# A change to a kernel

A Trainium2 kernel in raw Bass. Each change is traced through the code before it is run; then its result is given, and at the end why.

## The inputs

From the reference program:

~~~python
D_MODEL = 1024
BATCH = 1
SEQ = 1024
DEPTH = 1
DEC_BATCH = 8
DEC_SEQ = 4
PAST_LEN = 2048
PAGE_SIZE = 128
H_A = 8
DH_A = 64
W_A = H_A * DH_A
Q_BLOCK = 128
H_B = 8
DH_B = 64
W_B = H_B * DH_B
DECAY_LORA = 64
AAA_LORA = 64
GATE_LORA = 128
GN_EPS = 64e-5
N_GROUPS = 4
EXPERTS_PER_GROUP = 8
N_EXPERTS = N_GROUPS * EXPERTS_PER_GROUP
TOP_K_IN_GROUP = 2
D_EXPERT = 256
ROUTE_BLOCK = 256
NORM_EPS = 1e-6
FOX_COLS = 3 * W_A + H_A
RW_COLS = 3 * W_B + DECAY_LORA + AAA_LORA + GATE_LORA
GATE_COLS = 2 * D_MODEL
IN_COLS = FOX_COLS + RW_COLS + GATE_COLS
FOX_SPLITS = (W_A, 2 * W_A, 3 * W_A)
RW_SPLITS = (W_B, 2 * W_B, 3 * W_B, 3 * W_B + DECAY_LORA, 3 * W_B + DECAY_LORA + AAA_LORA)
kernel_name = "fox_rwkv7_hier_moe_step"
~~~

The reference program's inputs, by name, type and shape:

~~~text
x_prompt: float32 [1, 1024, 1024]
x_sample: float32 [8, 4, 1024]
cache_k: float32 [1, 160, 128, 8, 64]
cache_v: float32 [1, 160, 128, 8, 64]
cache_logf: float32 [1, 160, 128, 8]
page_table: int32 [8, 16]
state_wkv: float32 [1, 8, 8, 64, 64]
state_shift: float32 [1, 8, 1792]
norm_mix: float32 [1, 1024]
w_in: float32 [1, 1024, 5384]
b_f: float32 [1, 8]
mu_rw: float32 [1, 1792]
w0: float32 [1, 512]
w2: float32 [1, 64, 512]
a0: float32 [1, 512]
a2: float32 [1, 64, 512]
g2: float32 [1, 128, 512]
k_k: float32 [1, 512]
k_a: float32 [1, 512]
r_k: float32 [1, 8, 64]
lnx_w: float32 [1, 512]
lnx_b: float32 [1, 512]
p_a: float32 [1, 512, 1024]
p_b: float32 [1, 512, 1024]
w_o: float32 [1, 1024, 1024]
norm_ffn: float32 [1, 1024]
w_grp: float32 [1, 1024, 4]
w_exp: float32 [1, 1024, 32]
we_gate: float32 [1, 32, 1024, 256]
we_up: float32 [1, 32, 1024, 256]
we_down: float32 [1, 32, 256, 1024]
norm_final: float32 [1024]
~~~

## The kernel

This version passes the check below. Parts that the changes do not touch are left out, as marked.

~~~python
from contextlib import ExitStack, contextmanager
from itertools import accumulate
import numpy as np
import concourse.bass as bass
from concourse import mybir
P = 128
D = 1024
KD = D // P
SEQ, NB, TS = 1024, 8, 4
NS = NB * TS
NT = SEQ + NS
TT = SEQ // P
NTT = TT + 1
H, DH, W = 8, 64, 512
HP = H // 2
PAST, PAGE = 2048, 128
# ... lines 17 to 19 left out
EARLY = 2
RW = 3 * W + 64 + 64 + 128
FOX = 3 * W + H
# ... lines 23 to 39 stand in the diff
F32, BF16, I32 = mybir.dt.float32, mybir.dt.bfloat16, mybir.dt.int32
ALU, ACT = mybir.AluOpType, mybir.ActivationFunctionType
X = mybir.AxisListType.X
ds = bass.ds
VEC_FIELDS = [("norm_mix", 8), ("norm_ffn", 8), ("mu", 14), ("w0", 4), ("a0", 4), ("k_k", 4), ("k_a", 4),
              ("r_k", 4), ("lnx_w", 4), ("lnx_b", 4), ("b_f", 1)]
VEC_AT, _n = {}, 0
for _name, _k in VEC_FIELDS:
# ... lines 48 to 54 stand in the diff
    head = np.arange(P) // DH
    out["head_ones"] = (head[:, None] == head[None, :]).astype(np.float32)
# ... lines 57 to 70 stand in the diff
    out["own_past"] = np.concatenate([np.where(o, 0.0, NEG) for o in own], 1).astype(np.float32)
    q, tok = np.arange(P) % NS, np.arange(NS)[None, :]
    same = q[:, None] // TS == tok // TS
    out["seq_upper"] = (same & (q[:, None] < tok)).astype(np.float32)
    out["seq_upper_diag"] = (same & (q[:, None] <= tok)).astype(np.float32)
# ... lines 76 to 92 left out
class Steps:
    def __init__(self, sem):
        self.sem, self.n = sem, 0
    def done(self, ins):
# ... lines 97 to 100 left out
    def then(self, eng, ins):
        self.done(ins)
        self.settle(eng)
def build(nc, a, upto=99):
    with ExitStack() as ctx:
# ... lines 106 to 108 left out
        def sem(name):
            if name not in e.sems:
                e.sems[name] = nc.alloc_semaphore(name=name)
            return e.sems[name]
        e.sem = sem
        e.sb = lambda name, shape, dt=F32: ctx.enter_context(nc.sbuf_tensor(name, shape, dt))
        e.steps = {n: Steps(ctx.enter_context(nc.semaphore(f"{n}_steps"))) for n in ("dve", "act", "pool", "pe")}
# ... lines 116 to 120 left out
        e.ones = e.sb("ones", [P, SEQ])
# ... lines 122 to 124 left out
        e.c_rows = nc.dram_tensor("c_rows", (H, SEQ), F32, kind="Internal").ap()
        dram = lambda name, shape, dt=F32: nc.dram_tensor(name, shape, dt, kind="Internal").ap()
        e.CAP = NT
        e.table_d = dram("expert_table", (NE * e.CAP, 4), I32)
# ... lines 129 to 134 stand in the diff
        e.oaT = rows[:, KD * NT:].rearrange("p (k n) -> p k n", k=HP)
        e.x1 = rows[:, 0:NTT * D].rearrange("p (t d) -> p t d", t=NTT)
        e.beside_x1 = rows[:, NTT * D:]
        for n, stage in enumerate(STAGES):
            if n <= upto:
                stage(e)
            if len(e.sems) > 100:
                nc.clear_and_free_semaphores(list(e.sems.values()))
# ... lines 143 to 145 left out
def memory(e):
    with ExitStack() as ctx:
        sb = lambda name, shape, dt=F32: ctx.enter_context(e.nc.sbuf_tensor(name, shape, dt))
        ps = lambda name, shape, dt=F32: ctx.enter_context(e.nc.psum_tensor(name, shape, dt))
# ... lines 150 to 160 left out
BG = 4
CHUNKS = NPG // 2
SLOTS = [x for _g in range(NB // BG) for x in ([("keys", _g, _n) for _n in range(CHUNKS)] + [("first", _g, 0)]
                                              + [("values", _g, _n) for _n in range(CHUNKS)])]
def stage_fox(e):
    nc, a, sem = e.nc, e.a, e.sem
    N3 = NT // 3
    st = e.steps["dve"]
    UNITS_A = [(p, t) for p in range(HP) for t in TILE_ORDER]
    NU = len(UNITS_A)
    vec_loaded, const_loaded, table_loaded = sem("vec_loaded"), sem("const_loaded"), sem("table_loaded")
    x_loaded = [sem(f"x_loaded{k}") for k in range(KD)]
    w_loaded = [sem(f"qk_w_loaded{b}") for b in range(4)]
# ... lines 174 to 178 left out
    made, qk_act, qk_dve = sem("qk_made"), sem("qk_act"), sem("qk_dve")
# ... lines 180 to 197 left out
    with memory(e) as (sb, ps), nc.Block() as block:
# ... lines 199 to 211 left out
        spare = v_tok[:].rearrange("p t n -> p (t n)")
# ... lines 213 to 233 left out
        half = lambda s: slice(64 * s, 64 * s + 64)
# ... lines 235 to 262 left out
        def _(sp):
# ... lines 264 to 277 left out
            def load_page(i):
# ... lines 279 to 281 left out
                src = (a["cache_kT"][ds(n, 1)].squeeze(0) if is_key(i)
# ... lines 283 to 324 left out
        def _(pool):
            pages_of = lambda cache: cache.rearrange("n p h d -> (n p) (h d)") if len(cache.shape) == 4 else cache.rearrange("n p x -> (n p) x")
            rows = a["cache_v"].shape[0] * PAGE
# ... lines 328 to 357 left out
            for x in range(len(SLOTS)):
                kind, g, n = SLOTS[x]
# ... lines 360 to 364 left out
        def _(pe):
# ... lines 366 to 665 left out
        def _(dve):
# ... lines 667 to 680 left out
            dve.tensor_copy(e.identb[:], e.c("ident"))
# ... lines 682 to 702 left out
            for j in range(2, 2 * HP):
                dve.wait_ge(made, j + 1)
                dve.tensor_copy(qk[:, j, 2 * N3:NT], sets[j % 2][:, 2, 0:N3]).then_inc(qk_dve, 1)
                if j == HP:
                    dve.wait_ge(qs_zero, 1)
                    dve.wait_ge(qk_dve, HP)
                    for s in range(2):
                        for p in range(HP):
                            col = (2 * p + s) * TS
# ... lines 712 to 759 left out
            def normalise(u, s):
                n, mine = (UNITS_A[u][1] + 1) * P, stat[:, u % 2, s]
                dve.wait_ge(exped, 2 * u + s + 1)
                st.then(dve, dve.reciprocal(mine[:, 2:3], mine[:, 1:2]))
                dve.tensor_scalar(prob[:, u % 2, s, 0:n], prob[:, u % 2, s, 0:n], mine[:, 2:3], None,
                                  ALU.mult).then_inc(weighed, 1)
# ... lines 766 to 779 left out
            def keep_out(g, y):
                dve.wait_ge(d_turned, 2 * g + y + 1)
                for s in range(2):
                    for j in range(2):
# ... lines 784 to 786 left out
                        ins = dve.tensor_copy(e.oaT[half(s), p, at:at + BG * TS].rearrange("p (b t) -> p b t", b=BG),
# ... lines 788 to 820 left out
            def slot(x):
                kind, g, n = SLOTS[x]
# ... lines 823 to 848 left out
def stage_rwkv_front(e):
    nc, a, sem = e.nc, e.a, e.sem
# ... lines 851 to 856 left out
    e.alpha, e.beta = e.rw[:, 14:18], e.rw[:, 18:22]
    e.rho, e.gamma, e.val = e.u[:, 0:4], e.u[:, 4:8], e.u[:, 8:12]
    e.chunk_decay = rw("chunk_decay", [P, HP, NCH])
    w_loaded = [sem(f"rw_w_loaded{b}") for b in range(2)]
    made, kept = sem("rw_made"), sem("rw_kept")
    loaded, shifted, stored = sem("lora_loaded"), sem("rw_shifted"), sem("shift_stored")
    last_kept = sem("shift_kept")
    tanh_done, sg, sa, gl_done = sem("rw_tanh"), sem("rw_sig_z"), sem("rw_sig_a"), sem("rw_sig_g")
    made_z, made_a, sq_done, made_s = sem("rw_made_z"), sem("rw_made_a"), sem("rw_sq"), sem("rw_made_s")
# ... lines 866 to 874 stand in the diff
        w = sb("rw_w", [P, 2, KD, P])
        lora = sb("lora_w", [P, W])
        old = sb("shift_old", [P, 14, NB])
        last = sb("shift_last", [P, 14, NB + 1])
        t0, t2, t3, t4 = (sb(f"rw_t{n}", [P, NT]) for n in (0, 2, 3, 4))
        t1s = [sb(f"rw_t1_{b}", [P, NT]) for b in range(2)]
        keep = sb("keep", [P, NT], BF16)
        pp = [ps(f"rw_pp{b}", [P, 2, 512]) for b in range(2)]
# ... lines 883 to 888 stand in the diff
            sp.dma_start(w[:, 1], a["w_in"][8 + ORDER[1]]).then_inc(w_loaded[1], 16)
# ... lines 890 to 908 stand in the diff
                if u >= 2:
                    pe.wait_ge(kept, u - 1)
# ... lines 911 to 917 left out
                mm.then_inc(made, 1)
                if u in at_z:
                    p = at_z[u]
                    if p:
                        pe.wait_ge(sum_kept, p)
# ... lines 923 to 925 left out
                    quarter_products(lora[0:64, p * P:(p + 1) * P], e.u[0:64, 12]).then_inc(made_z, 1)
# ... lines 927 to 930 left out
                if u in at_s:
# ... lines 932 to 934 left out
                    quarter_products(e.c("head_ones"), t2[:]).then_inc(made_s, 1)
                if u in at_b:
                    p = at_b[u]
# ... lines 938 to 943 stand in the diff
                n, half = divmod(u, 2)
                act.wait_ge(made, u + 1)
                act.copy(e.u[:, ORDER[n], half * HN:(half + 1) * HN].rearrange("p (c n) -> p c n", c=2),
                         pp[u % 2][:, :, 0:QN]).then_inc(kept, 1)
# ... lines 948 to 950 left out
                if u in at_z:
# ... lines 952 to 954 left out
                    act.wait_ge(made_z, p + 1)
                    act.activation(quarters(t0[:]), banks, ACT.Sigmoid, bias=e.v("w0")[:, p:p + 1]).then_inc(sg, 1)
                if u in at_a:
                    p = at_a[u]
                    if p >= 2:
                        act.wait_ge(pair_done, p - 1)
                    act.wait_ge(made_a, p + 1)
                    act.activation(quarters(t1s[p % 2][:]), banks, ACT.Sigmoid, bias=e.v("a0")[:, p:p + 1]).then_inc(sa, 1)
# ... lines 963 to 965 left out
                    if p:
                        act.wait_ge(pair_done, p)
                    act.wait_ge(shifted, 3 + 2 * p)
                    act.activation(t2[:], e.gamma[:, p], ACT.Square, scale=e.v("k_k")[:, p:p + 1]).then_inc(sq_done, 1)
                if u in at_s:
                    p = at_s[u]
                    act.wait_ge(ss_max, p + 1)
                    act.activation(t2[:], t2[:], ACT.Sqrt).then_inc(rt, 1)
                if u - 2 in at_s:
# ... lines 975 to 977 left out
                    act.activation(t2[:], t3[:], ACT.Exp, scale=-1.0).then_inc(exps, 1)
                    act.activation(t1[:], t1[:], ACT.Exp)
                    act.wait_ge(exps, 2 * p + 1)
                    act.activation(t3[:], t3[:], ACT.Exp).then_inc(exps, 1)
                if u in at_b:
# ... lines 983 to 988 stand in the diff
            st.done(dve.memset(keep[:, 0:SEQ:C], 0.0))
            st.then(dve, dve.memset(keep[:, SEQ:NT:TS], 0.0))
# ... lines 991 to 1007 left out
            spare = e.alpha[:, HP - 1], e.beta[:, HP - 1]
# ... lines 1009 to 1012 left out
            for p in range(HP):
# ... lines 1014 to 1029 left out
                if p:
                    dve.wait_ge(made_b, p)
                dve.scalar_tensor_tensor(t4[:], r, e.v("r_k")[:, p:p + 1], k, ALU.mult, ALU.mult).then_inc(rk_ready, 1)
                dve.tensor_tensor(t1[:, m], t3[:, m], t0[:, m], ALU.subtract).then_inc(cum_ready, 1)
# ... lines 1034 to 1037 left out
                dve.tensor_tensor(k[:, m], k[:, m], t2[:, m], ALU.mult)
                dve.wait_ge(exps, 2 * p + 2)
                dve.tensor_tensor(e.alpha[:, p, m], e.alpha[:, p, m], t1[:, m], ALU.mult)
                dve.tensor_copy(e.chunk_decay[:, p], t3[:, C - 1:SEQ:C])
                dve.tensor_copy(e.sample_decay[:, p], t3[:, SEQ + TS - 1:NT:TS])
# ... lines 1043 to 1076 stand in the diff
        yp, zb = ps("scan_yp", [P, 512]), ps("scan_zb", [P, 512])
        xp, op = ps("scan_xp", [P, 2, HP, C]), ps("scan_op", [P, 2, HP, C])
# ... lines 1079 to 1097 stand in the diff
                j, third = divmod(x, 3)
                row, r = (j if kind == "gate" else 2 * KD + j), n % GATE_RING
                sp.dma_start(e.gate_d[row, :, third * GATE_N:(third + 1) * GATE_N], gate[:, r]).then_inc(gate_stored[r], 16)
                if kind == "gate" and third == 2 and j + 2 < 2 * KD:
                    sp.dma_start(gw[:, j % 2], a["w_in"][24 + j]).then_inc(w_loaded[j % 2], 16)
            sp.wait_ge(q["state_ready"], NCH + 1)
# ... lines 1104 to 1114 stand in the diff
            def units():
                for n, (kind, x) in enumerate(UNITS):
                    after(pe, q["unit_kept"], n - 1)
                    out = gp[n % 2]
                    j, third = divmod(x, 3)
                    at = slice(third * GATE_N, (third + 1) * GATE_N)
                    if kind == "gain":
# ... lines 1122 to 1132 stand in the diff
                        if k == KD - 1:
                            mm.then_inc(q["unit_made"], 1)
                        yield
            steps = units()
            def fill(count):
                for _ in range(count):
                    next(steps, None)
            def each(out, lhsT, rhs, start=True, stop=True):
                for p, hs in heads:
                    mm = pe.matmul(out(p, hs), lhsT(p, hs), rhs(p, hs), start=start, stop=stop)
                return mm
# ... lines 1144 to 1153 stand in the diff
                each(lambda p, hs: flat(g2[hs, p]), lambda p, hs: e.gamma[hs, p, at],
                     lambda p, hs: e.rw[hs, p:p + 15:14, at]).then_inc(q["made_g2"], 1)
# ... lines 1156 to 1176 stand in the diff
                pe.wait_ge(q["kept_g2"], 2 * c + 2)
                pe.wait_ge(q["state_ready"], c + 1)
                for p, hs in heads:
                    pe.matmul(xp[hs, 0, p], e.alpha[hs, p, at], state[hs, p], start=True, stop=False)
                    mm = pe.matmul(xp[hs, 0, p], mt[hs, b, p], vtok[hs, b, p], start=False, stop=True)
# ... lines 1182 to 1188 stand in the diff
                at = slice(c * C, c * C + C)
# ... lines 1190 to 1195 stand in the diff
                mm.then_inc(q["made_s"], 1)
                for p, hs in heads:
                    pe.matmul(op[hs, 0, p], e.rho[hs, p, at], state[hs, p], start=True, stop=False)
                    pe.matmul(op[hs, 0, p], rbt[hs, b, p], un[hs, p], start=False, stop=False)
                    mm = pe.matmul(op[hs, 0, p], rgt[hs, b, p], vtok[hs, b, p], start=False, stop=True)
                mm.then_inc(q["made_o"], 1)
            def turn(c):
                pe.wait_ge(q["gn_out"], c + 1)
                each(lambda p, hs: op[hs, 1, p], lambda p, hs: sqr[hs, p], lambda p, hs: ident[hs, hs]).then_inc(q["o_turned"], 1)
# ... lines 1205 to 1257 stand in the diff
                    after(act, gate_stored[n % GATE_RING], 16 * (n // GATE_RING))
                    act.copy(gate[:, n % GATE_RING], gp[n % 2][:, 0:GATE_N]).then_inc(q["unit_kept"], 1)
                    kept += 1
# ... lines 1261 to 1338 stand in the diff
                dve.reduce_sum(stat[:, 0], op[:, 0], X).then_inc(q["gn_sum"], 1)
                dve.wait_ge(q["gn_sum"], c + 1)
                dve.scalar_tensor_tensor(cent[:], stat[:, 0].unsqueeze(2).to_broadcast([P, HP, C]), -1.0 / DH, op[:, 0],
                                         ALU.mult, ALU.add).then_inc(q["gn_cent"], 1)
                dve.wait_ge(q["gn_cent"], c + 1)
                dve.tensor_tensor(sqr[:], cent[:], cent[:], ALU.mult).then_inc(q["gn_sq"], 1)
                dve.wait_ge(q["gn_sq"], c + 1)
                dve.reduce_sum(stat[:, 1], sqr[:], X).then_inc(q["gn_var"], 1)
            def normalise(c):
                dve.wait_ge(q["gn_root"], c + 1)
                dve.reciprocal(stat[:, 3], stat[:, 2]).then_inc(q["gn_rec"], 1)
                dve.wait_ge(q["gn_rec"], c + 1)
                dve.tensor_tensor(sqr[:], cent[:], stat[:, 3].unsqueeze(2).to_broadcast([P, HP, C]),
                                  ALU.mult).then_inc(q["gn_out"], 1)
            def add_gained(c):
                at = slice(c * C, c * C + C)
                dve.wait_ge(q["o_turned"], c + 1)
                for p in range(HP):
# ... lines 1357 to 1385 stand in the diff
    e.rw_mem.close()
    e.count = e.sb("count", [1, NE + 1], I32)
# ... lines 1388 to 1396 left out
    made, gated, summed, used = sem("mix_made"), sem("mix_gated"), sem("mix_summed"), sem("mix_used")
# ... lines 1398 to 1401 left out
    x_made, xo_kept, x_kept, x_turned, u_ready, l_made = (sem("rs_x_made"), sem("rs_xo_kept"), sem("rs_x_kept"), sem("rs_x_turned"), sem("rs_u_ready"),
# ... lines 1403 to 1407 left out
    NBK, HN = 4, SEQ // 2
    with memory(e) as (sb, ps), nc.Block() as block:
        wa, wb = sb("mix_wa", [P, 2, HP, P]), sb("mix_wb", [P, KD, HP, P])
        gate = sb("mix_gate", [P, 2, NT])
        gain = sb("rs_gain", [P, HP, NT])
        part = sb("mix_part", [P, 2, HN])
        empty = sb("empty", [P, NE * e.CAP // P * 4], I32)
        spare = e.xnT.rearrange("p k n -> p (k n)")
# ... lines 1416 to 1419 left out
        xs, cur, uv, bg = (by_token(x) for x in range(4))
# ... lines 1421 to 1424 left out
        ba, bb, bc = (ps(f"rs_{n}", [P, 512]) for n in ("grams", "xo", "tok"))
# ... lines 1426 to 1435 left out
        def _(sp):
# ... lines 1437 to 1459 left out
        def _(pool):
            pool.memset(empty[:], 1 << 24).then_inc(table_zero, 1)
        @block.tensor
        def _(pe):
            def product(n, weights, src):
# ... lines 1465 to 1474 left out
            ident = e.c("ident")
# ... lines 1476 to 1503 left out
            def lower(i):
                pe.wait_ge(u_ready, 2 * i + 2)
                src = cur if i else xs
# ... lines 1507 to 1514 left out
            def grow(p):
# ... lines 1516 to 1552 left out
        def _(act):
# ... lines 1554 to 1561 left out
        def _(dve):
            def keep_grams():
                mask = lambda name: e.c(name).unsqueeze(1).to_broadcast([P, HP, NS])
# ... lines 1565 to 1590 left out
            def mask_uv():
                dve.wait_ge(u_ready, 8)
                dve.wait_ge(tok_kept, 3)
                for p in range(HP):
                    ins = dve.tensor_tensor(uv_m[:, p], uv[:, p].unsqueeze(1).to_broadcast([P, NB, DH]),
# ... lines 1596 to 1608 left out
            def centre():
                dve.wait_ge(summed_heads, 1)
                st.then(dve, dve.scalar_tensor_tensor(flat(cent), sum_p, -1.0 / DH, flat(oT), ALU.mult, ALU.add))
                dve.tensor_tensor(sq, cent, cent, ALU.mult).then_inc(sq_in, 1)
# ... lines 1613 to 1683 left out
def stage_out_and_route(e):
    nc, a, sem = e.nc, e.a, e.sem
    st = e.steps["dve"]
    x_loaded = [sem(f"xr_loaded{b}") for b in range(3)]
    made, added, sq, std, rstd = sem("wo_made"), sem("x1_added"), sem("x1_sq"), sem("x1_std"), sem("x1_rstd")
# ... lines 1689 to 1694 left out
    kept = lambda name, shape: e.moe_w.enter_context(nc.sbuf_tensor(name, shape, F32))
# ... lines 1696 to 1699 left out
        spare = e.obT[:].rearrange("p h n -> p (h n)")
# ... lines 1701 to 1713 left out
        xp = [ps(f"x1_p{b}", [P, 2, 512]) for b in range(2)]
# ... lines 1715 to 1926 left out
def stage_moe(e):
    nc, a, sem = e.nc, e.a, e.sem
    NW, NG, TILES = 4, NE // 4, NE * R // P
# ... lines 1930 to 1933 left out
    ent_loaded, zero, turned, hT_act, hT_dve = (sem(f"moe_{n}") for n in ("ent_loaded", "zero", "turned", "hT_act", "hT_dve"))
    made_gu, silu, acted, a_turned, aT_ready = (sem(f"moe_{n}") for n in ("made_gu", "silu", "acted", "a_turned", "aT_ready"))
    made_y, y_act, y_dve = sem("moe_made_y"), sem("moe_y_act"), sem("moe_y_dve")
# ... lines 1937 to 1939 left out
        NL = NW - EARLY
# ... lines 1941 to 1951 left out
        hp, yp = ps("moe_hp", [P, 2, 512]), ps("moe_yp", [P, 2, 512])
        gu = [ps(f"moe_gu{b}", [P, 512]) for b in range(2)]
        ap = ps("moe_ap", [P, 512])
        half = KD // 2
        def after(eng, s, v):
            if v > 0:
                eng.wait_ge(s, v)
# ... lines 1959 to 2186 left out
    nc, a, sem = e.nc, e.a, e.sem
# ... lines 2188 to 2195 left out
        gain, junk = sb("gain", [P, D]), sb("f_junk", [P, D])
# ... lines 2197 to 2261 left out
        src = f[{"mu": "mu_rw"}.get(name, name)].reshape(-1)
        at = VEC_AT[name][0]
# ... lines 2264 to 2319 left out
~~~

## The check

Each version is built for the chip and then run in the instruction-level simulator with its race detector on. The run must end, and the outputs must be finite and agree with the reference within bounds. A version can fail by a data race, a semaphore race, a deadlock, NaN or inf, wrong values, a read of memory that it has not written, or a refusal by the build. The simulator fills memory that was never written with NaN and refuses most reads of bytes that still belong to an earlier tile.

## Change 1, to the kernel above

~~~diff
--- before.py
+++ after.py
@@ -23,17 +23,22 @@
 C = 64
 NCH = SEQ // C
 GATE_N, GATE_RING = NT // 3, 3
+SUB = 32
+HALF_CH = NCH // 2
+RING_T = 2
+SOLVE_STEPS = 6
 UNITS = []
-for _c in range(NCH):
-    if 6 <= _c < 12:
-        UNITS.append(("gain", 2 * (_c - 6)))
+for _c in range(1, NCH):
+    if 4 <= _c < 10:
+        UNITS.append(("gain", 2 * (_c - 4)))
     UNITS.append(("gate", 3 * _c))
-    if 6 <= _c < 12:
-        UNITS.append(("gain", 2 * (_c - 6) + 1))
+    if 4 <= _c < 10:
+        UNITS.append(("gain", 2 * (_c - 4) + 1))
     UNITS.extend([("gate", 3 * _c + 1), ("gate", 3 * _c + 2)])
-GAIN_STEPS = 3
-UNIT_STEPS = list(accumulate({"gate": KD, "gain": GAIN_STEPS}[_kind] for _kind, _ in UNITS))
-FILLS = ((0, 6, 0, 6, 2, 2, 1, 2, 1, 2, 1, 2, 1, 1), (3, 3, 3, 2, 2, 2, 1, 2, 1, 2, 2, 2, 1, 1))
+UNIT_STEPS = list(accumulate({"gate": KD, "gain": 1}[_kind] for _kind, _ in UNITS))
+FIRST_FILLS, FILLS, LAST_FILLS = (30, 34, 6), (7, 6, 6), (7, 4, 0)
+def fills_of(c):
+    return FIRST_FILLS if c == 0 else (FILLS if c < NCH else LAST_FILLS)
 NORM_EPS, GN_EPS = 1e-6, 64e-5
 NEG = -1.0e30
 EXP_HALF = float(np.exp(-0.5))
@@ -48,7 +53,6 @@
     VEC_AT[_name] = (_n, _n + _k)
     _n += _k
 NVEC = _n
-LEVELS = [1, 2, 4, 8, 16, 32]
 def shape_constants():
     out = {}
     out["ident"] = np.eye(P, dtype=np.float32)
@@ -57,14 +61,10 @@
     i, j = np.arange(P)[:, None], np.arange(P)[None, :]
     out["causal"] = np.where(j <= i, 0.0, NEG).astype(np.float32)
     t, s = (np.arange(P) % C)[:, None], np.arange(C)[None, :]
-    out["lower_eye"] = (t == s).astype(np.float32)
     out["upper"] = (t < s).astype(np.float32)
     out["upper_diag"] = (t <= s).astype(np.float32)
-    out["level0"] = -((t // 2 == s // 2) & (t % 2 == 1) & (s % 2 == 0)).astype(np.float32)
-    lv = [((s // (2 * z) == t // (2 * z)) & ((s // z) % 2 == 1) & ((t // z) % 2 == 0)).astype(np.float32)
-          for z in LEVELS]
-    lv[0] = -lv[0]
-    out["levels_t"] = np.concatenate(lv, 1)
+    out["minus_lower"] = -(s < t).astype(np.float32)
+    out["across"] = ((t < SUB) & (s >= SUB)).astype(np.float32)
     row, key = np.arange(P), np.arange(NS)
     own = [((row // NS)[:, None] + 4 * g == (key // TS)[None, :]) & ((row % TS)[:, None] >= (key % TS)[None, :])
            for g in range(2)]
@@ -129,6 +129,8 @@
         e.gate_d = dram("gate_rows", (2 * KD + HP, P, NT))
         e.xn_d = dram("xn_rows", (P, KD, NT))
         e.lf_d = dram("lf_rows", (H, NB * PAST))
+        e.l_d = dram("l_blocks", (2, 2, SUB, NCH, HP, SUB))
+        e.t_d = dram("t_blocks", (2, 2, 2, SUB, NCH, HP, SUB))
         e.h_d, e.y2_d = dram("h_rows", (NTT * P, D)), dram("y2", (2 * NT, D))
         rows = e.sb("rows", [P, (KD + HP) * NT])
         e.xnT = rows[:, 0:KD * NT].rearrange("p (k n) -> p k n", k=KD)
@@ -866,9 +868,12 @@
     ss_max, rt, exps, rk_ready, made_b, sum_kept = (sem("rw_ss_max"), sem("rw_root"), sem("rw_exps"),
                                                     sem("rw_rk"), sem("rw_made_b"), sem("rw_sum_kept"))
     cum_ready, pair_done = sem("rw_cum"), sem("rw_pair_done")
+    gate_kept, gate_stored = sem("rw_gate_kept"), sem("rw_gate_stored")
+    l_made, l_masked, l_stored = sem("rw_l_made"), sem("rw_l_masked"), sem("rw_l_stored")
     st = e.steps["dve"]
     ORDER = [12, 13] + [x for p in range(HP) for x in (HP + p, p)] + [2 * HP + p for p in range(HP)]
     NU, HN, QN = 2 * len(ORDER), NT // 2, NT // 4
+    GATES = 2
     BACK = (6, 7, 0, 1, 2, 3, 4, 5)
     at_z, at_a, at_s, at_b = ({u + 6 * p: p for p in range(HP)} for u in (4, 5, 6, 9))
     with memory(e) as (sb, ps), nc.Block() as block:
@@ -883,6 +888,9 @@
         qp = ps("rw_qp", [P, 4, 512])
         quarters = lambda x: x.rearrange("p (c n) -> p c n", c=4)
         banks = qp[:, :, 0:QN]
+        l_banks = [qp[:, x].rearrange("p (c h n) -> p c h n", c=2, h=HP) for x in range(4)]
+        l_stage = [x[:, 0:4 * HP * C].rearrange("p (c h n) -> p c h n", c=4, h=HP)
+                   for x in (t1s[0], t1s[1], t2, t4)]
         @block.sync
         def _(sp):
             sp.dma_start(w[:, 0], a["w_in"][8 + ORDER[0]]).then_inc(w_loaded[0], 16)
@@ -890,19 +898,52 @@
             sp.dma_start(old[:], a["shiftT"]).then_inc(loaded, 16)
             sp.dma_start(lora[0:64, :], a["w2"]).then_inc(loaded, 16)
             sp.dma_start(lora[64:P, :], a["a2"]).then_inc(loaded, 16)
-            for n in range(2, len(ORDER)):
+            for n in range(2, len(ORDER) + 1):
                 sp.wait_ge(made, 2 * (n - 1))
-                sp.dma_start(w[:, n % 2], a["w_in"][8 + ORDER[n]]).then_inc(w_loaded[n % 2], 16)
+                sp.dma_start(w[:, n % 2], a["w_in"][8 + ORDER[n] if n < len(ORDER) else 22]).then_inc(w_loaded[n % 2], 16)
+            def store_l(k):
+                sp.wait_ge(l_masked, 2 * k + 2)
+                for x in range(2):
+                    for b in range(2):
+                        at = slice(64 * x + SUB * b, 64 * x + SUB * b + SUB)
+                        sp.dma_start(e.l_d[x, b, :, 4 * k:4 * k + 4].rearrange("i c h j -> i (c h) j"),
+                                     l_stage[k][at].rearrange("p c h n -> p (c h) n")[:, :, SUB * b:SUB * b + SUB]
+                                     ).then_inc(l_stored, 16)
+            def store_gate(h):
+                sp.wait_ge(gate_kept, h + 1)
+                sp.dma_start(e.gate_d[0, :, h * HN:(h + 1) * HN], t3[:, h * HN:(h + 1) * HN]).then_inc(gate_stored, 16)
+            store_gate(0)
+            store_l(0)
+            store_l(1)
+            store_gate(1)
+            store_l(2)
+            store_l(3)
             sp.wait_ge(last_kept, len(ORDER))
             sp.dma_start(a["shift_out"], last[:]).then_inc(stored, 16)
             sp.wait_ge(stored, 16)
+            sp.wait_ge(gate_stored, 16 * GATES)
+            sp.wait_ge(l_stored, 16 * 16)
         @block.tensor
         def _(pe):
             def quarter_products(weights, source):
                 for c in range(4):
                     mm = pe.matmul(qp[:, c, 0:QN], weights, source[:, c * QN:(c + 1) * QN], start=True, stop=True)
                 return mm
-            for u in range(NU):
+            def lower_grams(g):
+                pe.wait_ge(pair_done, HP)
+                if g:
+                    pe.wait_ge(l_masked, 4 * g)
+                else:
+                    pe.wait_ge(sum_kept, HP)
+                for y in range(HALF_CH):
+                    at = slice((g * HALF_CH + y) * C, (g * HALF_CH + y + 1) * C)
+                    for p in range(HP):
+                        for s in range(2):
+                            hs = slice(64 * s, 64 * s + 64)
+                            mm = pe.matmul(l_banks[y // 2][hs, y % 2, p], e.alpha[hs, p, at], e.beta[hs, p, at],
+                                           start=True, stop=True)
+                mm.then_inc(l_made, 1)
+            for u in range(NU + GATES):
                 n, half = divmod(u, 2)
                 if half == 0:
                     pe.wait_ge(w_loaded[n % 2], 16 * (n // 2 + 1))
@@ -938,6 +979,8 @@
                     pe.wait_ge(ss_max, p + 1)
                     pe.wait_ge(rk_ready, p + 1)
                     quarter_products(e.c("head_ones"), t4[:]).then_inc(made_b, 1)
+                if u >= NU:
+                    lower_grams(u - NU)
         @block.scalar
         def _(act):
             for u in range(NU):
@@ -983,6 +1026,12 @@
                     p = at_b[u]
                     act.wait_ge(made_b, p + 1)
                     act.copy(quarters(e.obT[:, p]), banks).then_inc(sum_kept, 1)
+            act.wait_ge(pair_done, HP)
+            for h in range(GATES):
+                u = NU + h
+                act.wait_ge(made, u + 1)
+                act.copy(t3[:, h * HN:(h + 1) * HN].rearrange("p (c n) -> p c n", c=2),
+                         pp[u % 2][:, :, 0:QN]).then_inc(gate_kept, 1)
         @block.vector
         def _(dve):
             st.then(dve, dve.memset(keep[:], 1.0))
@@ -1043,34 +1092,52 @@
                 dve.tensor_tensor(r[:, m], r[:, m], t3[:, m], ALU.mult).then_inc(pair_done, 1)
             dve.wait_ge(pair_done, HP)
             dve.wait_ge(made_a, HP)
-            for p in range(HP):
+            def value(p):
                 shift(10 + p, (e.u[:, 12], t0[:])[p % 2])
                 dve.wait_ge(shifted, 11 + p)
                 dve.wait_ge(sum_kept, p + 1)
                 dve.tensor_tensor(e.obT[:, p], e.obT[:, p], e.val[:, p], ALU.mult)
+            def mask_lower(g):
+                mask = e.c("minus_lower").unsqueeze(1).to_broadcast([P, 2 * HP, C])
+                dve.wait_ge(l_made, g + 1)
+                if g:
+                    dve.wait_ge(made_b, HP)
+                for x in range(4):
+                    to = l_stage[2 * g + x // 2][:, x % 2 * 2:x % 2 * 2 + 2].rearrange("p c h n -> p (c h) n")
+                    dve.tensor_tensor(to, l_banks[x].rearrange("p c h n -> p (c h) n"), mask, ALU.mult).then_inc(l_masked, 1)
+            value(0)
+            value(1)
+            mask_lower(0)
+            value(2)
+            value(3)
+            mask_lower(1)
 def stage_rwkv_scan(e):
     nc, a, sem = e.nc, e.a, e.sem
     stored = sem("scan_stored")
-    names = ("made_g kept_g1 l_masked lt_ready t_ready masked made_g2 kept_g2 made_tok kept_tok kept_v made_y kept_y made_z "
+    names = ("made_g kept_g1 masked made_g2 kept_g2 made_tok kept_tok kept_v made_y kept_y made_z "
              "t_upd made_x kept_x made_u kept_u made_s made_o state_add state_ready gn_sum gn_cent gn_sq gn_var "
              "gn_root gn_rec gn_out o_turned o_stored unit_made unit_kept").split()
     q = {n: sem(f"scan_{n}") for n in names}
     w_loaded = [sem(f"gate_w_loaded{b}") for b in range(2)]
     gate_stored = [sem(f"gate_stored{s}") for s in range(GATE_RING)]
     g2_loaded = sem("scan_g2_loaded")
-    NL = len(LEVELS) - 1
+    ring_zero, blocks_loaded, solved, blocks_stored = (sem("ring_zero"), sem("blocks_loaded"), sem("blocks_solved"),
+                                                       sem("blocks_stored"))
+    turned, turned_stored = sem("blocks_turned"), sem("turned_stored")
+    t_loaded = [sem(f"t_loaded{r}") for r in range(RING_T)]
     with memory(e) as (sb, ps), nc.Block() as block:
         two = lambda name: sb(name, [P, 2, HP, C])
         rbt, mt, rgt = two("rbt"), two("mt"), two("rgt")
         btok, gtok, vtok = two("btok"), two("gtok"), two("vtok")
         tt = two("tt")
-        lt, ltm = sb("lt", [P, HP, C]), sb("ltm", [P, NL, HP, C])
-        tl, ys = sb("tl", [P, HP, C]), sb("ys", [P, HP, C])
-        xs, un = sb("xs", [P, HP, C]), sb("un", [P, HP, C])
+        ltm, ys, un = sb("ltm", [P, HP, C]), sb("ys", [P, HP, C]), sb("un", [P, HP, C])
         state, grown = sb("state_t", [P, HP, C]), sb("state_grown", [P, HP, C])
         cent, sqr = sb("gn_cent_t", [P, HP, C]), sb("gn_sqr", [P, HP, C])
         stat = sb("gn_stat", [P, 4, HP])
         gw = sb("gate_w", [P, 2, KD, P])
+        ring = sb("t_ring", [P, RING_T, 2, HP, C])
+        blocks, spare = sb("t_blocks_sb", [P, SUB, SUB]), sb("t_spare", [P, SUB // 2, SUB])
+        xs = e.ones[:, P:P + HP * C].rearrange("p (h n) -> p h n", h=HP)
         g2w = e.ones[:, W:2 * W]
         gate = e.u[:, 12, 0:GATE_RING * GATE_N].rearrange("p (s n) -> p s n", s=GATE_RING)
         b1, b2 = ps("scan_b1", [P, 512]), ps("scan_b2", [P, 512])
@@ -1079,19 +1146,21 @@
         gp = [ps(f"gate_p{b}", [P, 512]) for b in range(2)]
         pair_of = lambda bank: bank[:].rearrange("p (h x n) -> p h x n", h=HP, x=2)
         halves = lambda bank: bank[:].rearrange("p (x h n) -> p x h n", x=2, h=HP)
-        g1, g2, zp = pair_of(b1), pair_of(b2), pair_of(zb)
-        tk, lv = halves(b1), halves(zb)
+        g1, g2 = pair_of(b1), pair_of(b2)
+        tk = halves(b1)
+        yt, vt = halves(yp)[:, 0], halves(yp)[:, 1]
+        zt = halves(zb)[:, 0]
         heads = [(p, slice(64 * s, 64 * s + 64)) for p in range(HP) for s in range(2)]
         bc = lambda x: x.unsqueeze(1).to_broadcast([P, HP, C])
         flat = lambda x: x.rearrange("p a n -> p (a n)")
-        ypv = yp[:, 0:HP * C].rearrange("p (h n) -> p h n", h=HP)
+        t_rows, t_cols = (lambda c: ring[:, c % RING_T, 0]), (lambda c: ring[:, c % RING_T, 1])
         def after(eng, s, v):
             if v > 0:
                 eng.wait_ge(s, v)
         @block.sync
         def _(sp):
-            for j in range(2):
-                sp.dma_start(gw[:, j], a["w_in"][22 + j]).then_inc(w_loaded[j], 16)
+            for j in range(1, 3):
+                sp.dma_start(gw[:, j % 2], a["w_in"][22 + j]).then_inc(w_loaded[j % 2], 16)
             sp.dma_start(g2w, a["g2"]).then_inc(g2_loaded, 16)
             for n, (kind, x) in enumerate(UNITS):
                 sp.wait_ge(q["unit_kept"], n + 1)
@@ -1104,11 +1173,49 @@
             sp.dma_start(a["wkv_prompt"], state[:]).then_inc(stored, 16)
             sp.wait_ge(stored, 16)
             for s in range(GATE_RING):
-                sp.wait_ge(gate_stored[s], 16 * ((len(UNITS)) // GATE_RING))
+                sp.wait_ge(gate_stored[s], 16 * ((len(UNITS) + GATE_RING - 1 - s) // GATE_RING))
         @block.gpsimd
         def _(pool):
+            quarters = [(x, b, slice(32 * (2 * x + b), 32 * (2 * x + b) + 32)) for x in range(2) for b in range(2)]
+            def load_blocks(g):
+                if g:
+                    pool.wait_ge(blocks_stored, 64 * g)
+                    pool.wait_ge(turned, 2 * g)
+                for x, b, at in quarters:
+                    src = e.l_d[x, b, :, g * HALF_CH:(g + 1) * HALF_CH].rearrange("i c h j -> (c h) i j")
+                    pool.dma_start(blocks[at], src).then_inc(blocks_loaded, 16)
+            def store_blocks(g):
+                to = lambda kind, x, b: e.t_d[kind, x, b, :, g * HALF_CH:(g + 1) * HALF_CH].rearrange("i c h j -> (c h) i j")
+                pool.wait_ge(solved, g + 1)
+                for x, b, at in quarters:
+                    pool.dma_start(to(0, x, b), blocks[at]).then_inc(blocks_stored, 16)
+                for y in range(2):
+                    pool.wait_ge(turned, 2 * g + y + 1)
+                    for x, b, at in quarters:
+                        pool.dma_start(to(1, x, b)[:, y * SUB // 2:(y + 1) * SUB // 2], spare[at]).then_inc(turned_stored, 16)
+            def load_ring(c):
+                r, g = c % RING_T, c // HALF_CH
+                pool.wait_ge(blocks_stored, 64 * (g + 1))
+                pool.wait_ge(turned_stored, 128 * (g + 1))
+                if c >= RING_T:
+                    pool.wait_ge(q["t_upd"], c - RING_T + 1)
+                else:
+                    pool.wait_ge(ring_zero, 1)
+                for kind in range(2):
+                    for x, b, _ in quarters:
+                        at, col = slice(64 * x + SUB * b, 64 * x + SUB * b + SUB), slice(SUB * b, SUB * b + SUB)
+                        pool.dma_start(ring[at, r, kind, :, col], e.t_d[kind, x, b, :, c]).then_inc(t_loaded[r], 16)
+            load_blocks(0)
+            pool.memset(ring[:], 0.0).then_inc(ring_zero, 1)
             pool.tensor_copy(e.sample[:, 0:12], e.rw[:, 0:12, SEQ:NT])
             pool.tensor_copy(e.sample[:, 14:22], e.rw[:, 14:22, SEQ:NT])
+            store_blocks(0)
+            for c in range(NCH):
+                if c == RING_T:
+                    load_blocks(1)
+                if c == HALF_CH:
+                    store_blocks(1)
+                load_ring(c)
         @block.tensor
         def _(pe):
             ident = e.c("ident")
@@ -1122,11 +1229,10 @@
                         pe.wait_ge(g2_loaded, 16)
                         pe.matmul(out[:, 0:GATE_N], g2w[:, j * P:(j + 1) * P], e.u[:, 13, at], start=True,
                                   stop=True).then_inc(q["unit_made"], 1)
-                        for _ in range(GAIN_STEPS):
-                            yield
+                        yield
                         continue
                     if third == 0:
-                        pe.wait_ge(w_loaded[j % 2], 16 * (j // 2 + 1))
+                        pe.wait_ge(w_loaded[j % 2], 16 * ((j + 1) // 2))
                     for k in range(KD):
                         mm = pe.matmul(out[:, 0:GATE_N], gw[:, j % 2, k, :], e.xnT[:, k, at],
                                        start=(k == 0), stop=(k == KD - 1))
@@ -1144,10 +1250,9 @@
             def grams(c):
                 at = slice(c * C, c * C + C)
                 after(pe, q["kept_tok"], 2 * c)
-                after(pe, q["t_upd"], NL * c)
+                after(pe, q["kept_v"], c)
                 each(lambda p, hs: flat(g1[hs, p]), lambda p, hs: e.beta[hs, p, at], lambda p, hs: e.rw[hs, p:p + 15:14, at])
-                each(lambda p, hs: lv[hs, 0, p], lambda p, hs: e.alpha[hs, p, at], lambda p, hs: e.beta[hs, p, at])
-                each(lambda p, hs: lv[hs, 1, p], lambda p, hs: e.val[hs, p, at], lambda p, hs: ident[hs, hs]).then_inc(q["made_g"], 1)
+                each(lambda p, hs: vt[hs, p], lambda p, hs: e.val[hs, p, at], lambda p, hs: ident[hs, hs]).then_inc(q["made_g"], 1)
             def grams2(c):
                 at = slice(c * C, c * C + C)
                 after(pe, q["kept_g2"], 2 * c)
@@ -1156,21 +1261,20 @@
             def tokens(c):
                 at = slice(c * C, c * C + C)
                 pe.wait_ge(q["kept_g1"], c + 1)
+                pe.wait_ge(q["masked"], c + 1)
                 each(lambda p, hs: tk[hs, 0, p], lambda p, hs: e.beta[hs, p, at], lambda p, hs: ident[hs, hs])
                 each(lambda p, hs: tk[hs, 1, p], lambda p, hs: e.gamma[hs, p, at], lambda p, hs: ident[hs, hs]).then_inc(q["made_tok"], 1)
-            def level_y(c, l):
-                if l == 0:
-                    pe.wait_ge(q["t_ready"], 2 * c + 2)
-                    pe.wait_ge(q["masked"], c + 1)
-                after(pe, q["t_upd"], c * NL + l)
-                each(lambda p, hs: ypv[hs, p], lambda p, hs: ltm[hs, l, p], lambda p, hs: tl[hs, p]).then_inc(q["made_y"], 1)
-            def level_z(c, b, l):
-                if l == 0:
-                    pe.wait_ge(q["kept_v"], c + 1)
-                pe.wait_ge(q["kept_y"], c * NL + l + 1)
-                if l < NL - 1:
-                    each(lambda p, hs: zp[hs, p, 0], lambda p, hs: tt[hs, b, p], lambda p, hs: ys[hs, p])
-                each(lambda p, hs: zp[hs, p, 1], lambda p, hs: ys[hs, p], lambda p, hs: tt[hs, b, p]).then_inc(q["made_z"], 1)
+            def across(c):
+                pe.wait_ge(t_loaded[c % RING_T], 128 * (c // RING_T + 1))
+                pe.wait_ge(q["masked"], c + 1)
+                after(pe, q["kept_y"], c)
+                rows = t_rows(c)
+                each(lambda p, hs: yt[hs, p], lambda p, hs: ltm[hs, p], lambda p, hs: rows[hs, p]).then_inc(q["made_y"], 1)
+            def corner(c):
+                pe.wait_ge(q["kept_y"], c + 1)
+                after(pe, q["t_upd"], c)
+                cols = t_cols(c)
+                each(lambda p, hs: zt[hs, p], lambda p, hs: ys[hs, p], lambda p, hs: cols[hs, p]).then_inc(q["made_z"], 1)
             def x(c, b):
                 at = slice(c * C, c * C + C)
                 pe.wait_ge(q["kept_v"], c + 1)
@@ -1182,7 +1286,7 @@
                 mm.then_inc(q["made_x"], 1)
             def u(c, b):
                 pe.wait_ge(q["kept_x"], c + 1)
-                pe.wait_ge(q["t_upd"], NL * (c + 1))
+                pe.wait_ge(q["t_upd"], c + 1)
                 after(pe, q["o_stored"], c)
                 each(lambda p, hs: op[hs, 1, p], lambda p, hs: tt[hs, b, p], lambda p, hs: xs[hs, p]).then_inc(q["made_u"], 1)
             def s_and_o(c, b):
@@ -1190,6 +1294,7 @@
                 pe.wait_ge(q["kept_u"], c + 1)
                 pe.wait_ge(q["kept_tok"], 2 * c + 2)
                 pe.wait_ge(q["kept_g1"], c + 1)
+                after(pe, q["gn_cent"], c)
                 for p, hs in heads:
                     pe.matmul(xp[hs, 1, p], btok[hs, b, p], un[hs, p], start=True, stop=False)
                     mm = pe.matmul(xp[hs, 1, p], gtok[hs, b, p], vtok[hs, b, p], start=False, stop=True)
@@ -1205,53 +1310,34 @@
             for c in range(NCH + 1):
                 b, m, d = c % 2, c - 1, 1 - c % 2
                 A, B = c < NCH, c > 0
-                f = FILLS[min(c, 1)]
+                f = fills_of(c)
                 if B:
                     x(m, d)
-                    fill(f[0])
                 if A:
                     grams(c)
-                    fill(f[1])
+                fill(f[0])
                 if B:
                     u(m, d)
-                    fill(f[2] if A else 0)
                 if A:
                     grams2(c)
-                    fill(f[3])
+                fill(f[1])
                 if B:
                     s_and_o(m, d)
                 if A:
                     tokens(c)
-                    fill(f[4])
-                    level_y(c, 0)
-                    fill(f[5])
-                    level_z(c, b, 0)
-                    fill(f[6])
-                    level_y(c, 1)
-                    fill(f[7])
-                    level_z(c, b, 1)
-                    fill(f[8])
-                    level_y(c, 2)
-                    fill(f[9])
-                    level_z(c, b, 2)
-                    fill(f[10])
+                    across(c)
+                fill(f[2])
+                if A:
+                    corner(c)
                 if B:
                     turn(m)
-                if A:
-                    level_y(c, 3)
-                    fill(f[11])
-                    level_z(c, b, 3)
-                    fill(f[12])
-                    level_y(c, 4)
-                    fill(f[13])
-                    level_z(c, b, 4)
             fill(UNIT_STEPS[-1])
         @block.scalar
         def _(act):
             kept = 0
             def keep_units(c, point):
                 nonlocal kept
-                done = sum(FILLS[min(x, 1)][y] for x in range(c) for y in range(14)) + sum(FILLS[min(c, 1)][:point + 1])
+                done = sum(sum(fills_of(x)) for x in range(c)) + sum(fills_of(c)[:point + 1])
                 while kept < len(UNITS) and UNIT_STEPS[kept] <= done:
                     n = kept
                     act.wait_ge(q["unit_made"], n + 1)
@@ -1261,78 +1347,72 @@
             for c in range(NCH + 1):
                 b, m = c % 2, c - 1
                 A, B = c < NCH, c > 0
-                def keep_y(l):
-                    act.wait_ge(q["made_y"], c * NL + l + 1)
-                    act.copy(ys[:], ypv).then_inc(q["kept_y"], 1)
                 if B:
                     act.wait_ge(q["made_x"], m + 1)
-                    act.copy(xs[:], xp[:, 0]).then_inc(q["kept_x"], 1)
-                    keep_units(c, 0)
+                    act.copy(xs, xp[:, 0]).then_inc(q["kept_x"], 1)
                 if A:
                     act.wait_ge(q["made_g"], c + 1)
-                    act.wait_ge(q["l_masked"], c + 1)
-                    act.copy(vtok[:, b], lv[:, 1]).then_inc(q["kept_v"], 1)
-                    keep_units(c, 1)
+                    act.copy(vtok[:, b], vt).then_inc(q["kept_v"], 1)
+                keep_units(c, 0)
                 if B:
                     act.wait_ge(q["made_u"], m + 1)
                     act.mul(un[:], op[:, 1], -1.0).then_inc(q["kept_u"], 1)
+                keep_units(c, 1)
                 if A:
-                    keep_units(c, 3)
                     act.wait_ge(q["made_tok"], c + 1)
                     act.copy(btok[:, b], tk[:, 0]).then_inc(q["kept_tok"], 1)
                     act.copy(gtok[:, b], tk[:, 1]).then_inc(q["kept_tok"], 1)
-                    keep_y(0)
-                    keep_units(c, 5)
-                    keep_y(1)
-                    keep_units(c, 7)
+                    act.wait_ge(q["made_y"], c + 1)
+                    act.copy(ys[:], yt).then_inc(q["kept_y"], 1)
                 if B:
                     act.wait_ge(q["gn_var"], m + 1)
                     act.activation(stat[:, 2], stat[:, 1], ACT.Sqrt, scale=1.0 / DH, bias=e.eps[:, 1:2]).then_inc(q["gn_root"], 1)
-                if A:
-                    keep_y(2)
-                    keep_units(c, 9)
-                    keep_y(3)
-                    keep_units(c, 11)
-                    keep_y(4)
-                    keep_units(c, 13)
+                keep_units(c, 2)
             for n in range(kept, len(UNITS)):
                 act.wait_ge(q["unit_made"], n + 1)
                 after(act, gate_stored[n % GATE_RING], 16 * (n // GATE_RING))
                 act.copy(gate[:, n % GATE_RING], gp[n % 2][:, 0:GATE_N]).then_inc(q["unit_kept"], 1)
         @block.vector
         def _(dve):
+            st = e.steps["dve"]
             dve.memset(state[:], 0.0).then_inc(q["state_ready"], 1)
+            product = spare[:].rearrange("p i j -> p (i j)")
+            def solve(g):
+                dve.wait_ge(blocks_loaded, 64 * (g + 1))
+                if g:
+                    dve.wait_ge(turned_stored, 128 * g)
+                for j in range(1, SUB - 1):
+                    n = SUB - 1 - j
+                    grow = product[:, 0:n * j].rearrange("p (i c) -> p i c", i=n)
+                    st.then(dve, dve.tensor_tensor(grow, blocks[:, j + 1:, j:j + 1].to_broadcast([P, n, j]),
+                                                   blocks[:, j:j + 1, 0:j].to_broadcast([P, n, j]), ALU.mult))
+                    st.then(dve, dve.tensor_tensor(blocks[:, j + 1:, 0:j], blocks[:, j + 1:, 0:j], grow, ALU.add))
+                    yield
+                dve.memset(blocks[:].rearrange("p i j -> p (i j)")[:, 0:SUB * SUB:SUB + 1], 1.0).then_inc(solved, 1)
+                dve.wait_ge(solved, g + 1)
+                for y in range(2):
+                    if y:
+                        dve.wait_ge(turned_stored, 128 * g + 64)
+                    half = blocks[:, :, y * SUB // 2:(y + 1) * SUB // 2].rearrange("p i j -> p j i")
+                    dve.tensor_copy(spare[:], half).then_inc(turned, 1)
+                    yield
             def prepare(c, b):
-                lv_t = e.c("levels_t")
                 dve.wait_ge(q["made_g"], c + 1)
-                dve.tensor_copy(lt[:], g1[:, :, 1, :]).then_inc(q["lt_ready"], 1)
-                dve.tensor_tensor(tl[:], lv[:, 0], bc(e.c("level0")), ALU.mult).then_inc(q["l_masked"], 1)
-                dve.wait_ge(q["lt_ready"], 2 * c + 1)
-                dve.tensor_tensor(tt[:, b], lt[:], bc(lv_t[:, 0:C]), ALU.mult).then_inc(q["lt_ready"], 1)
-                dve.wait_ge(q["l_masked"], c + 1)
-                dve.tensor_tensor(tl[:], tl[:], bc(e.c("lower_eye")), ALU.add).then_inc(q["t_ready"], 1)
-                dve.wait_ge(q["lt_ready"], 2 * c + 2)
-                dve.tensor_tensor(tt[:, b], tt[:, b], bc(e.c("lower_eye")), ALU.add).then_inc(q["t_ready"], 1)
+                dve.tensor_tensor(ltm[:], g1[:, :, 1, :], bc(e.c("across")), ALU.mult).then_inc(q["masked"], 1)
                 dve.tensor_tensor(rbt[:, b], g1[:, :, 0, :], bc(e.c("upper_diag")), ALU.mult).then_inc(q["kept_g1"], 1)
-                for l in range(NL):
-                    ins = dve.tensor_tensor(ltm[:, l], lt[:], bc(lv_t[:, (l + 1) * C:(l + 2) * C]), ALU.mult)
-                ins.then_inc(q["masked"], 1)
             def prepare2(c, b):
                 dve.wait_ge(q["made_g2"], c + 1)
                 dve.tensor_tensor(mt[:, b], g2[:, :, 1, :], bc(e.c("upper")), ALU.mult).then_inc(q["kept_g2"], 1)
                 dve.tensor_tensor(rgt[:, b], g2[:, :, 0, :], bc(e.c("upper_diag")), ALU.mult).then_inc(q["kept_g2"], 1)
-            def update(c, b, l):
-                n = c * NL + l
-                dve.wait_ge(q["made_z"], n + 1)
-                dve.wait_ge(q["t_ready"], 2 * c + 2)
-                after(dve, q["t_upd"], n)
-                if l < NL - 1:
-                    dve.tensor_tensor(tl[:], tl[:], zp[:, :, 0, :], ALU.subtract)
-                dve.tensor_tensor(tt[:, b], tt[:, b], zp[:, :, 1, :], ALU.subtract).then_inc(q["t_upd"], 1)
+            def update(c, b):
+                dve.wait_ge(q["made_z"], c + 1)
+                dve.wait_ge(t_loaded[c % RING_T], 128 * (c // RING_T + 1))
+                dve.tensor_tensor(tt[:, b], t_cols(c), zt, ALU.subtract).then_inc(q["t_upd"], 1)
             def new_state(c):
-                dve.wait_ge(q["made_o"], c + 1)
+                dve.wait_ge(q["made_s"], c + 1)
                 dve.tensor_tensor(grown[:], state[:], xp[:, 1], ALU.add).then_inc(q["state_add"], 1)
                 dve.wait_ge(q["state_add"], c + 1)
+                dve.wait_ge(q["made_o"], c + 1)
                 dve.tensor_tensor(state[:], grown[:], e.chunk_decay[:, :, c:c + 1].to_broadcast([P, HP, C]),
                                   ALU.mult).then_inc(q["state_ready"], 1)
             def centre(c):
@@ -1357,29 +1437,26 @@
                     ins = dve.scalar_tensor_tensor(e.obT[:, p, at], op[:, 1, p], e.v("lnx_w")[:, p:p + 1], e.obT[:, p, at],
                                                    ALU.mult, ALU.add)
                 ins.then_inc(q["o_stored"], 1)
+            for _ in solve(0):
+                pass
+            later = solve(1)
             for c in range(NCH + 1):
                 b, m = c % 2, c - 1
                 A, B = c < NCH, c > 0
                 if A:
                     prepare(c, b)
+                    prepare2(c, b)
                 if B:
                     new_state(m)
+                    centre(m)
+                    normalise(m)
+                if RING_T <= c < HALF_CH:
+                    for _ in range(SOLVE_STEPS):
+                        next(later, None)
                 if A:
-                    prepare2(c, b)
-                    update(c, b, 0)
-                if B:
-                    centre(m)
-                if A:
-                    update(c, b, 1)
-                if B:
-                    normalise(m)
-                if A:
-                    update(c, b, 2)
-                    update(c, b, 3)
+                    update(c, b)
                 if B:
                     add_gained(m)
-                if A:
-                    update(c, b, 4)
 def stage_mix(e):
     nc, a, sem = e.nc, e.a, e.sem
     st = e.steps["dve"]
~~~

### Trace

1. Hunks in order.
 - Constants: `UNITS` starts at chunk 1, a gain is one step, and fills become triples.
 - Masks: `minus_lower` and `across` replace `lower_eye`, `level0` and `levels_t`.
 - DRAM: `l_d`, `t_d`.
 - Front stage: weight 22 as a 15th load, two gate units through `pp` into `t3`, L grams in `qp`, masked copies in `t1s`, `t2`, `t4`, stores to `l_d`.
 - Scan SBUF and PSUM: `ring`, `blocks`, `spare`; `xs` in `e.ones`; `vt` and `yt` in bank `yp`, `zt` in `zb`.
 - Scan SP and Pool: first weights j=1,2; block loads and stores; ring loads.
 - Scan PE, ACT, DVE: `across`, `corner`, `solve`, a single `update`, new order.

2. Space in the scan. Its tensors: seven `two` 14336, `ltm/ys/un` 3072, four of 1024 make 4096, `stat` 64, `gw` 8192, `ring` 4096, `blocks` 4096, `spare` 2048, in all 40000 bytes. The front holds w 8192, lora 2048, 448, 504, six t of 4224 = 25344, keep 2112, in all 38648, and it passed beside the same long-lived tensors. The difference is 1352; the masks shrink from 512 to 128 columns, saving 1536. The scan sits below a peak that fitted, so this closes.

3. Front loads and units. n=14 waits `made` 26, so `w[:,0]` is free. PE u=28 waits `w_loaded[0]` 128, which is 8 loads (0,2,..,14). `kept` waits are 27 and 28 against 28 increments. ACT waits `made` 29 and 30. Is `t3` free? ACT waits `pair_done` 4, incremented by the last product that reads `t3`. `gate_d` row 0 gets 528 columns twice. This closes.

4. L grams. `lower_grams(0)` waits `sum_kept` 4, so the last ACT read of `qp` (u=27) is done; group 1 waits `l_masked` 4. Bank x holds chunks 2x, 2x+1, and they land in `l_stage[2*g + x//2]` at `x%2*2`. `store_l(k)` waits 2k+2, at most 8, of 8 increments. `t4` is read by PE for `made_b`; `mask_lower(1)` waits `made_b` 4 before writing it. `t1s` and `t2` had their last uses before `pair_done` 4. 16 DMAs match `16 * 16`. ACT reads `pp` while DVE reads `qp`, so banks differ.

5. Is the solve the right inverse? The old update was T = T - T L T, giving (I+L)^-1. `blocks` holds N = -L, strictly lower. Step j adds `B[i,j]*B[j,0:j]` to rows above j. Column j changes only in steps above j, so `B[i,j]` is still N; row j is final after steps below j. j runs 1..30; row 31 needs no further step. The temporary needs at most 15*16=240 of 512 elements. Diagonal stride 33 from 0 to 1023 is 32 elements. Each multiply and add goes through `st.then`, so the read after write on DVE has its wait.

6. Layout. Partition `32*(2x+b)+(c h)` has 8*4=32 rows. `(c h)` merges with strides 128 and 32. The load takes `i` and `j` as free dimensions, and kind 1 stores `spare[j,i]`, so `t_cols` is T transposed. `ltm` = L21^T at rows 0..31, columns 32..63. `across` gives L21 T1 at rows 32.., `corner` gives (T2 L21 T1)^T at rows 0..31, and `t_cols - zt` is the transposed inverse. Off-diagonal blocks of the ring are zero from `memset`, and loads wait `ring_zero`. No NaN enters.

7. Semaphores of the blocks. `blocks_loaded` and `blocks_stored` gain 64 per group, `turned` 2, `turned_stored` 64 per half. `y=1` waits `128*g+64` before overwriting `spare`; `solve(1)` waits 128 before using it as product. `load_blocks(1)` waits stored 64 and turned 2. `t_loaded[r]` gains 8*16=128 per load; c=0, 2, 14 wait 128, 256, 1024. A ring slot is reloaded after `t_upd >= c-1`, which follows `made_z` of chunk c-2 and so both PE readers. This closes.

8. Does the split solve deadlock? It has 32 yields; c=2..7 offers 36 `next` calls. At c=7 the 32nd waits `turned_stored` 192. Pool must have passed `load_ring(7)`, which waits `t_upd` 6; DVE has done seven updates by then. Pool then enters `store_blocks(1)`: `solved` 2 and `turned` 3 are posted. DVE proceeds, posting `turned` 4. At c=2 `normalise(1)` waits `gn_root`, behind ACT's `kept_y` 3, behind `across(2)`, behind `load_ring(2)`, which needs `t_upd` 1 and `load_blocks(1)`, both available. No cycle.

9. Bank `yp` holds both `vt` and `yt`. Can `across(c)` write `yt` while ACT copies `vt`? It does not wait on `kept_v`. For c>=1, `s_and_o` waits `kept_u`, an ACT instruction after the `vt` copy; the Trainium skill (TensorE page, queue depths) gives ACT as strict FIFO, and its increments fire on completion. For c=0 there is no `s_and_o`. But `fill(30)` starts unit 2, whose wait is `unit_kept` 1, and ACT posts it after the `vt` copy. Thus ordered. In reverse, `grams(c)` follows `corner(c-1)`, which waited `kept_y` c.

10. Other banks. `b1`: `tokens` waits both DVE readers, `grams` waits `kept_tok` 2c. `b2`: `kept_g2` 2c. `zb`: `t_upd` c. `xp`: `new_state` reads after `made_s` while PE writes only `op`; the next `x` waits `state_ready`, and `state` is overwritten after `made_o`. `op`: `u` waits `o_stored`, and `turn` waits `gn_out`. The Trainium skill (PSUM page) puts collisions at bank and quadrant; each pair above is ordered.

11. Fill bookkeeping. Steps total 45*8+12=372; fills give 70+285+11=366, and the final fill finishes. ACT's `keep_units(c,0)` follows only `made_x` and `made_g`, both issued before that fill; point 1 follows `made_u`; point 2 follows `made_y` and `gn_var`, both before or independent of that fill. Weights: j=1,2 wait 16; j=3 waits 32; j=15 waits 128 of 8 loads. Final stores: (59-s)//3 = 19 for each slot of 57 units.

12. `xs` in `e.ones[:,128:384]`: `g2w` occupies 512..1023, so there is no overlap. Whether a later stage reads ones in 128..383 is in lines left out. Removed mask names likewise have no user in printed lines.

13. DRAM `t_d`: the group 1 stores touch chunks 8..15 against chunk 7 of `load_ring(7)`, so no bytes are shared.

14. Weighing: no fault follows from the printed lines. The riskiest access is PE's write of `yt` beside ACT's read of `vt` at c=0, closed by `after(pe, q["unit_kept"], n - 1)` inside `fill(30)`. The remaining doubt is unseen use of `e.ones`. A pass is forecast.

Verdict before the run: it passes the check (chance of passing: 78 in 100).

### Result

The version passed the check. It also gave the right result on a Trainium2 chip.

## Why change 1 passed

A near version deadlocked:

~~~text
DeadlockException: Deadlock detected!
simulate(): machine quiescent with 12 timeline(s) still parked — deadlock:
  Core 0: DVE waits for ACT, ACT waits for PE, PE waits for PL, PL waits for DVE.
  The program has branches, so an instruction said to be still to come may never run.
  Core 0: DVE is stuck at I-11259 (Reciprocal, kernel.py:1429): scan_gn_root (Sem162) is 7 and must be >= 8. ACT I-10612 (Activation, kernel.py:1369) would add 1, but comes 1 instruction after I-10610, where ACT is stuck; 8 more instructions would add to it.
[cut]
~~~

From that version to this one:

~~~diff
--- before.py
+++ after.py
@@ -1451,5 +1451,5 @@
                     centre(m)
                     normalise(m)
-                if RING_T < c <= HALF_CH:
+                if RING_T <= c < HALF_CH:
                     for _ in range(SOLVE_STEPS):
                         next(later, None)
~~~

The tightest place is where DVE shares its time between the chunk loop and the second block solve. `solve(1)` yields 32 times: j = 1 to 30, then two halves. The memset that increments `solved`, and `turned` 3, come in call 31; `turned` 4 comes in call 32. Pool issues `store_blocks(1)` before `load_ring(8)`, so those posts must not sit behind anything that needs chunk 8's ring slot. `if RING_T <= c < HALF_CH:` gives six trips, c = 2 to 7, 36 calls; calls 31 and 32 fall at c = 7.

The near version's `RING_T < c <= HALF_CH` runs c = 3 to 8. By the end of c = 7 it has made 30 calls, and call 31 stands after `normalise(7)` at c = 8. That waits `gn_root` 8, the message's "is 7 and must be >= 8". ACT's Sqrt stands behind the copy that waits `made_y` 9, PE's `across(8)` waits `t_loaded[0]` 640, and Pool waits `solved` 2 from DVE. This is the printed ring DVE, ACT, PE, PL; the semaphores of ACT, PE and Pool are read from the code, as the message is cut. The deciding rule comes from the code: each engine works through its own program in order.

The trace in hindsight. The forecast was right. Step 8 decided it: 32 yields against 36 calls, with Pool able to pass `load_ring(7)` on `t_upd` 6 after seven updates. It placed the last posts at c = 7 but did not spell out that `normalise(7)` at c = 8 depends on them, and step 14 named the `yt` and `vt` bank as riskiest instead. Step 12 rested on left-out lines about later readers of `e.ones`, and step 2 on unseen long-lived tensors; the passing build and correct values, on the chip too, settle both for this version.

To carry over. When a long computation is split into calls inside another engine loop, count the calls up to the one that posts the semaphore, and check that it comes before the first wait in that loop that depends, through the other engines, on that post.
